# A change to a kernel

A Trainium2 kernel in Tile. Each change is traced through the code before it is run; then its result is given, and at the end why.

## The inputs

From the reference program:

~~~python
D_MODEL = 2048
BATCH = 1
SEQ = 256
DEPTH = 1
SSM_WIDTH = D_MODEL // 2
SSM_GROUP_CH = 16
SSM_GROUPS = SSM_WIDTH // SSM_GROUP_CH
SSM_STATE = 64
N_HEADS = 8
HEAD_DIM = 128
N_KV_HEADS = 2
GQA_GROUP = N_HEADS // N_KV_HEADS
ATTN_WIDTH = N_HEADS * HEAD_DIM
KV_WIDTH = N_KV_HEADS * HEAD_DIM
MIX_WIDTH = SSM_WIDTH + ATTN_WIDTH
N_IDX_HEADS = 16
IDX_DIM = 64
INDEX_TOPK = 256
Q_BLOCK = 128
D_FF = 5632
CONV_WIDTH = 3
LN_EPS = 1e-5
DEEPNORM_ALPHA = (2.0 * DEPTH) ** 0.25
DEEPNORM_BETA = (8.0 * DEPTH) ** -0.25
IN_SPLITS = (SSM_WIDTH, ATTN_WIDTH, KV_WIDTH, KV_WIDTH, N_IDX_HEADS * IDX_DIM, IDX_DIM, N_IDX_HEADS)
N_IN = sum(IN_SPLITS)
kernel_name = "hymba_s5_dsa_alibi_convffn_deepnorm"
_drawn_inputs = setup_inputs
def setup_inputs(seed: int = 0) -> dict:
    key = jax.random.key(seed)
    ks = jax.random.split(key, 24)
    f32 = jnp.float32
    L = DEPTH
    def nrm(k, shape, scale):
        return jax.random.normal(k, shape, f32) * scale
    n = jnp.arange(SSM_STATE, dtype=f32)
    G, P, HG = SSM_GROUPS, SSM_STATE, SSM_GROUP_CH
    return {
        "x": nrm(ks[0], (BATCH, SEQ, D_MODEL), 1.0),
        "w_in": nrm(ks[1], (L, D_MODEL, N_IN), D_MODEL ** -0.5),
        "ssm_a_re": -0.5 * jnp.exp(nrm(ks[2], (L, G, P), 0.02)),
        "ssm_a_im": math.pi * n + nrm(ks[3], (L, G, P), 0.02),
        "ssm_log_dt": jax.random.uniform(ks[4], (L, G), f32, math.log(1e-3), math.log(1e-1)),
        "ssm_b_re": nrm(ks[5], (L, G, P, HG), (2.0 * HG) ** -0.5),
        "ssm_b_im": nrm(ks[6], (L, G, P, HG), (2.0 * HG) ** -0.5),
        "ssm_c_re": nrm(ks[7], (L, G, HG, P), P ** -0.5),
        "ssm_c_im": nrm(ks[8], (L, G, HG, P), P ** -0.5),
        "ssm_d": nrm(ks[9], (L, G, HG), 1.0),
        "w_glu": nrm(ks[10], (L, SSM_WIDTH, SSM_WIDTH), SSM_WIDTH ** -0.5),
        "b_glu": nrm(ks[11], (L, SSM_WIDTH), 0.01),
        "w_out": nrm(ks[12], (L, MIX_WIDTH, D_MODEL), MIX_WIDTH ** -0.5 * DEEPNORM_BETA),
        "ln1_g": 1.0 + nrm(ks[13], (L, D_MODEL), 0.02),
        "ln1_b": nrm(ks[14], (L, D_MODEL), 0.02),
        "w_up": nrm(ks[15], (L, D_MODEL, D_FF), D_MODEL ** -0.5),
        "w_gate": nrm(ks[16], (L, D_MODEL, D_FF), D_MODEL ** -0.5),
        "conv_w": nrm(ks[17], (L, CONV_WIDTH, D_FF), CONV_WIDTH ** -0.5),
        "conv_b": nrm(ks[18], (L, D_FF), 0.01),
        "w_down": nrm(ks[19], (L, D_FF, D_MODEL), D_FF ** -0.5 * DEEPNORM_BETA),
        "ln2_g": 1.0 + nrm(ks[20], (L, D_MODEL), 0.02),
        "ln2_b": nrm(ks[21], (L, D_MODEL), 0.02),
    }
def setup_inputs(seed=0):
    import zlib
    import numpy as np
    out = dict(_drawn_inputs(seed))
    spreads = {}
    factors = {'ssm_a_re': 64.0,
     'ssm_a_im': 47.944,
     'ssm_log_dt': 50.008,
     'ssm_b_re': 64.0,
     'ssm_b_im': 64.0,
     'ssm_c_re': 64.0,
     'ssm_c_im': 64.0,
     'b_glu': 64.0,
     'conv_b': 8.0,
     'ln2_g': 8.271,
     'ln2_b': 7.952}
    for name, (base, spread) in spreads.items():
        noise = np.random.default_rng([zlib.crc32(name.encode()), seed]).standard_normal(out[name].shape)
        drawn = base * np.exp(spread * noise) if base else spread * noise
        out[name] = __import__('jax').numpy.asarray(drawn.astype(out[name].dtype))
    for name, factor in factors.items():
        out[name] = (out[name] * factor).astype(out[name].dtype)
    return out
~~~

## The kernel

This version passes the check below. Parts that the changes do not touch are left out, as marked.

~~~python
import math
from contextlib import ExitStack
import numpy as np
import concourse.bass as bass
import concourse.tile as tile
from concourse import mybir
from concourse._compat import with_exitstack
F32 = mybir.dt.float32
F32R = mybir.dt.float32r
I32 = mybir.dt.int32
AF = mybir.ActivationFunctionType
ALU = mybir.AluOpType
AX = mybir.AxisListType
PSUM = bass.MemoryType.PSUM
P = 128
S = 256
D = 2048
NF = 44
ALPHA = 2.0 ** 0.25
EPS = 1e-5
NEG = -1e30
OUT = -3e38
MAGIC = 1.5 * 2.0 ** 23
N_KEEP = 64
SCALE = 128.0 ** -0.5
WARM = 16
SSM_FROM = 6
LEAD = 5
LAG = 5
PACE = 4
BY_DMA = range(0)
PRM = {}
# ... lines 33 to 37 left out
NPRM = _o
CST = {}
# ... lines 40 to 44 left out
NCST = _o
CST_FIRST = CST["twice"][0]
def _constants():
    c = np.zeros((P, NCST), np.float32)
    def put(name, a):
        o, w = CST[name]
        c[:, o:o + w] = a
# ... lines 52 to 67 left out
def block_kernel(ctx: ExitStack, tc: tile.TileContext, x_t, x_n, prm_d, cst_d, ssm_d, w_u_d, w_in_d, w_kw_d, w_v_d,
                 w_glu_d, w_out_d, w_up_d, w_gate4_d, w_gate_d, w_down_d, ln_d, out_d):
    nc = tc.nc
    V, A, G, T = nc.vector, nc.scalar, nc.gpsimd, nc.tensor
    def pool(name, bufs=1, **kw):
        return tc.tile_pool(name=name, bufs=bufs, **kw)
    const = ctx.enter_context(pool("const"))
    wraw = ctx.enter_context(pool("wraw", 3))
    wh = ctx.enter_context(pool("wh", 4))
# ... lines 77 to 97 left out
    def load():
        src = halves[state["next"]]
        raw = wraw.tile([P, 1024], F32, name="raw")
        nc.sync.dma_start(out=raw[:, :src.shape[1]], in_=src)
        n = state["next"]
        raws.append((raw, src.shape[1], special.get(n), src if n in BY_DMA else None))
        state["next"] += 1
    def fetch():
        with tc.high_priority():
# ... lines 107 to 109 left out
            h = own[0]() if own else wh.tile([P, 1024], F32R, name="wh")
            A.activation(h[:, :w], raw[:, :w], AF.Copy)
            l = own[1]() if own else wl.tile([P, 1024], F32R, name="wl")
# ... lines 113 to 118 left out
    def next_half():
        while len(ready) < state["ahead"] and state["next"] < len(halves):
            fetch()
        return ready.pop(0)
    background = []
    def add_bg(gen, every):
        background.append([gen, every, 0])
    def pump():
        for job in list(background):
            job[2] += 1
            if job[2] >= job[1]:
                job[2] = 0
                if next(job[0], "end") == "end":
                    background.remove(job)
    def drain(gen=None):
        for job in list(background):
            if gen is None or job[0] is gen:
                for _ in job[0]:
                    pass
                background.remove(job)
    tables = []
    def in_turn(*args, **kw):
        if tables:
            with tc.issue_after(tables[-1]):
                ins = A.activation(*args, **kw)
        else:
            ins = A.activation(*args, **kw)
        tables.append(ins.ins)
    def split(h, l, src):
        A.activation(h, src, AF.Copy)
        V.tensor_sub(l, src, h.bitcast(F32))
    def mm3(out, lh, rh, start, stop):
        T.matmul(out, lhsT=lh[0], rhs=rh[0], start=start, stop=False)
        T.matmul(out, lhsT=lh[1], rhs=rh[0], start=False, stop=False)
        return T.matmul(out, lhsT=lh[0], rhs=rh[1], start=False, stop=stop).ins
    def act_tiles(what):
        return [ahl.tile([P, 4, 2, S], F32R, name=f"{what}{j}", tag=f"hl{j}") for j in range(4)]
    def both_parts(tiles):
        return [(t[:, :, 0, :], t[:, :, 1, :]) for t in tiles]
    def wide_half(out, half, tiles, kh):
        def passes(low):
            for k in range(8):
                r = tiles[(kh * 8 + k) // 4][:, k % 4]
                yield low, half[low][:, k * P:(k + 1) * P], r[:, 0] if low else r
        steps = list(passes(1)) + list(passes(0)) if kh else list(passes(0)) + list(passes(1))
        for i, (low, w, r) in enumerate(steps):
            ins = T.matmul(out[:, 0] if low else out, lhsT=w, rhs=r, start=kh == 0 and i == 0, stop=kh == 1 and i == 15)
        return ins.ins
    def add_parts(t, hi, lo):
        A.activation(t, lo, AF.Copy)
        V.tensor_tensor(t, t, hi, op=ALU.add)
    def kt_of(tiles, kt):
        h, l = tiles[kt // 4]
        return h[:, kt % 4, :], l[:, kt % 4, :]
    prm = const.tile([P, NPRM], F32, name="prm")
    cst = const.tile([P, NCST], F32, name="cst")
    pre = ctx.enter_context(ExitStack())
    proj = pre.enter_context(pool("proj"))
    tmp = ExitStack()
    at = ctx.enter_context(pool("att", side="right"))
    st = tmp.enter_context(pool("ssmt", side="right"))
    x_tiles = act_tiles("x")
    xt = both_parts(x_tiles)
    raw_b = st.tile([P, 2, 512], F32, name="raw_b", tag="t3")
    raw_c = proj.tile([P, 2, 512], F32, name="raw_c", tag="kv")
    xraw = [proj.tile([P, 1024], F32, name=f"xraw{j}", tag=("qi0", "qi1", "q0", "q1")[j]) for j in range(4)]
    def load_x(j, c=slice(0, 1024)):
        with tc.high_priority():
            nc.sync.dma_start(out=xraw[j][:, c], in_=x_t[:, j * 1024 + c.start:j * 1024 + c.stop])
            h, l = (t[:, c.start // S:c.stop // S] for t in xt[j])
            split(h, l, xraw[j][:, c].rearrange("p (a b) -> p a b", b=S))
    def load_some(t, src, lo, hi):
        nc.sync.dma_start(out=t[:, lo:hi], in_=src[:, lo:hi])
    first_loads = ExitStack()
    first_loads.enter_context(tc.manual_schedule(engines={mybir.EngineType.SP}))
    pieces = [slice(0, 512), slice(512, 1024)]
    def by_pieces(n):
        with tc.high_priority():
            raw, h, l = wraw.tile([P, 1024], F32, name="raw"), wh.tile([P, 1024], F32R, name="wh"), wl.tile([P, 1024], F32R, name="wl")
        ready.append((h, l))
        for c in pieces:
            yield
            with tc.high_priority():
                load_some(raw, halves[n], c.start, c.stop)
                split(h[:, c], l[:, c], raw[:, c])
    first_halves = [by_pieces(n) for n in range(3)]
    for g in first_halves:
        next(g)
    state["next"] = 3
    load_some(prm, prm_d, 0, PRM["d"][0])
    for c in pieces:
        load_x(0, c)
        next(first_halves[0], None)
    for g in first_halves[1:]:
        for _ in pieces:
            next(g, None)
    load_some(prm, prm_d, PRM["d"][0], NPRM)
    for c in pieces:
# ... lines 217 to 223 left out
    def pc(name, i=None):
        o, w = PRM[name]
        return prm[:, o:o + w] if i is None else prm[:, o + i:o + i + 1]
    def cc(name, i=None):
        o, w = CST[name]
        return cst[:, o:o + w] if i is None else cst[:, o + i:o + i + 1]
    ident = cc("ident")
    ps = pre.enter_context(pool("ps", space=PSUM))
    def acc_tile():
        return ps.tile([P, 512], F32, name="acc", bufs=2)
    def misc_tile():
        return ps.tile([P, 512], F32, name="misc", bufs=2)
    pb = ExitStack()
    psb = pb.enter_context(pool("psb", space=PSUM))
    warm = st.tile([P, 1024], mybir.dt.bfloat16, name="warm", tag="ustk")[:, :512]
    V.memset(warm, 1.0)
    wp = misc_tile()
    for _ in range(WARM):
        T.matmul(wp, lhsT=warm[:, :P], rhs=warm, start=True, stop=True)
    def ws_tile(evac, m=P):
        acc = acc_tile()[:m, :S]
        for kt in range(16):
            if kt % 8 == 0:
                half = next_half()
            c = (kt % 8) * m
            mm3(acc, (half[0][:, c:c + m], half[1][:, c:c + m]), kt_of(xt, kt), kt == 0, kt == 15)
            pump()
        with tc.high_priority():
            return evac(acc)
    evacs = []
    def proj_tile(name, t=None):
        if t is None:
            t = proj.tile([P, S], F32, name=name)
        evacs.append(ws_tile(lambda acc: A.activation(t, acc[:, :S], AF.Copy)).ins)
        return t
    def proj_four(name):
        t = proj.tile([P, 4, S], F32, name=name)
        return [proj_tile(name, t[:, i]) for i in range(4)]
    ut, yt, hs = [], [], {}
    def u_tile(ct, acc):
        t = proj.tile([P, 2, P], F32, name=f"u{ct}")
        A.activation(t.rearrange("p two k -> p k two"), acc.rearrange("p (k two) -> p k two", two=2), AF.Copy)
        ut.append(t)
    bu = psb.tile([P, 2, 2, 512], F32, name="bu")
    accs = [a[:, :S] for a in [acc_tile(), acc_tile()] + [bu[:, i, j] for i in range(2) for j in range(2)]]
    for n in range(12):
        q, pair = divmod(n, 3)
        half = next_half()
        if n == 5:
            load_some(cst, cst_d, 0, CST_FIRST)
            load_some(raw_b.rearrange("p a b -> p (a b)"), ssm_d[:, :1024], 0, 1024)
        if n == 7:
            load_some(raw_c.rearrange("p a b -> p (a b)"), ssm_d[:, 1024:], 0, 1024)
            load_some(cst, cst_d, CST_FIRST, NCST)
        for t in range(2):
            for k in range(4):
                c = slice((4 * t + k) * P, (4 * t + k + 1) * P)
                mm3(accs[2 * pair + t], (half[0][:, c], half[1][:, c]), kt_of(xt, 4 * q + k), q == 0 and k == 0, q == 3 and k == 3)
        if q == 3:
            with tc.high_priority():
                for t in range(2):
                    u_tile(2 * pair + t, accs[2 * pair + t])
    first_loads.close()
    sc = ExitStack()
    ssmc = sc.enter_context(pool("ssmc"))
    bt = ssmc.tile([P, 8, 2, 2, P], F32, name="bt")
    cbd = [ssmc.tile([P, 32, 32], F32, name=f"cbd{i}") for i in range(4)]
    dfull = ssmc.tile([P, 8, 4, 32], F32, name="dfull")
    f2 = ssmc.tile([P, 32], F32, name="f2")
    r2 = ssmc.tile([P, 32], F32, name="r2")
    tab = [ssmc.tile([P, 2, 512], F32, name=n) for n in ("cos0", "sin0")]
    def by_pair(out, a, bi, row):
        for s_ in range(2):
            for ch in range(4):
                i = bi * 8 + ch * 2 + s_
                ins = A.activation(out[:, s_, ch * 128:(ch + 1) * 128], row, AF.Copy, scale=a[:, i:i + 1])
        return ins.ins
    def angles(bi, c, s):
        by_pair(c, f2, bi, cc("iota"))
        V.tensor_scalar(s, c, MAGIC, MAGIC, op0=ALU.add, op1=ALU.subtract)
        V.tensor_tensor(c, c, s, op=ALU.subtract)
        in_turn(s, c, AF.Sin, scale=2.0 * math.pi)
        A.activation(c, c, AF.Abs)
        in_turn(c, c, AF.Sin, scale=-2.0 * math.pi, bias=cc("halfpi"))
        return tables[-1]
    small = [at.tile([P, w // 32, 32], F32, name=f"small{i}", tag=t, bufs=n)
             for t, w, n in (("rel", 512, 2), ("score", S, 2), ("kbdl", 512, 1)) for i in range(n)]
    small = [t[:, i] for t in small for i in range(t.shape[1])]
    def t32(dt=F32):
        t = small.pop(0)
        return t if dt == F32 else t.bitcast(dt)
    def tt(a, b, op, o=None):
        o = t32() if o is None else o
        V.tensor_tensor(o, a, b, op=op)
        return o
    def ts(a, s1, op0, s2=None, op1=None, o=None):
        o = t32() if o is None else o
        if op1 is None:
            V.tensor_scalar(o, a, s1, None, op0=op0)
        else:
            V.tensor_scalar(o, a, s1, s2, op0=op0, op1=op1)
        return o
    def stt(a, s, b, op0, op1, o=None):
        o = t32() if o is None else o
        V.scalar_tensor_tensor(o, a, s, b, op0=op0, op1=op1)
        return o
    def round_of(a, k):
        y = ts(a, k, ALU.mult)
        return ts(y, MAGIC, ALU.add, MAGIC, ALU.subtract, y)
    def exp_parts(a):
        a = ts(a, 88.0, ALU.min, -100.0, ALU.max)
# ... lines 335 to 344 left out
        V.tensor_scalar(two, n, 127.0, 8388608.0, op0=ALU.add, op1=ALU.mult)
# ... lines 346 to 361 left out
    sh = t32()
    in_turn(sh, tha, AF.Sin, scale=0.5)
    den = tt(tt(a_re, a_re, ALU.mult), tt(a_im, a_im, ALU.mult), ALU.add)
    rd = t32()
# ... lines 366 to 375 left out
    fr = tt(tt(tt(nr, a_re, ALU.mult), tt(ni, a_im, ALU.mult), ALU.add), rd, ALU.mult)
    fi = tt(tt(tt(ni, a_re, ALU.mult), tt(nr, a_im, ALU.mult), ALU.subtract), rd, ALU.mult)
    frs = tt(fr, sg, ALU.mult)
    fis = tt(fi, sg, ALU.mult)
# ... lines 380 to 382 left out
    def bc(a):
        return a.unsqueeze(2).broadcast_to([P, 32, 16])
    work = {}
    for what, u_, v_ in (("b", st.tile([P, 2, 32, 16], F32, name="uvB", tag="t5"), st.tile([P, 2, 32, 16], F32, name="oB", tag="t1a")),
                         ("c", proj.tile([P, 2, 32, 16], F32, name="uvC", tag="q0"), proj.tile([P, 2, 32, 16], F32, name="oC", tag="q1"))):
        work[what] = u_, [v_[:, 0], v_[:, 1]]
    def cmul(what, ra, xa, rb, xb, op, o=None):
        uv, free = work[what]
        V.tensor_tensor(uv[:, 0], xa, bc(ra), op=ALU.mult)
        V.tensor_tensor(uv[:, 1], xb, bc(rb), op=ALU.mult)
        if o is None:
            o = free.pop(0)
        V.tensor_tensor(o, uv[:, 0], uv[:, 1], op=op)
        return o
# ... lines 397 to 399 left out
    def blockdiag(dst, src):
        for g in range(2):
            ins = A.activation(dst[:, :, g * 16:g * 16 + 16], src, AF.Copy, scale=cc("mg", g))
        return ins.ins
    bbd = [st.tile([P, 32, 2, 32], F32, name=f"bbd{i}", tag=("cs", "t12b")[i]) for i in range(2)]
# ... lines 405 to 422 left out
    def direct():
# ... lines 424 to 432 left out
        for ct in range(8):
            for q in range(4):
                o = dp[32 * q:32 * q + 32, ct * 32:ct * 32 + 32]
                pr = ct * 4 + q
                T.matmul(o, lhsT=bbd[0][:, pr, 0, :], rhs=cbd[0][:, pr, :], start=True, stop=False)
                T.matmul(o, lhsT=bbd[1][:, pr, 0, :], rhs=cbd[1][:, pr, :], start=False, stop=True)
            yield
        dm = proj.tile([P, 8, 32], F32, name="dm", tag="kw")
        V.tensor_tensor(dm, cc("m32").unsqueeze(1).broadcast_to([P, 8, 32]),
                        pc("d").unsqueeze(2).broadcast_to([P, 8, 32]), op=ALU.mult)
        V.tensor_tensor(dm, dm, dp[:, :256].rearrange("p (a b) -> p a b", b=32), op=ALU.add)
        for q in range(4):
            A.activation(dfull[:, :, q, :], dm, AF.Copy, scale=cc("mq", q))
    def ssm_in(bi):
        ustk = st.tile([P, 2, 2, P], F32, name="ustk")
        for c in range(2):
            for h in range(2):
                for sd in range(2):
                    q = 2 * h + sd
                    for e in range(2):
                        r = 64 * sd + 32 * e
                        nc.sync.dma_start(out=ustk[r:r + 32, c, h, :], in_=ut[2 * bi + c][32 * q:32 * q + 32, 1 - e, :])
        def t4(name):
            return st.tile([P, 2, 512], F32, name=name)
        if bi == 0:
            c, s = tab
        else:
            cs = st.tile([P, 2, 2, 512], F32, name="cs")
            c, s = cs[:, 0], cs[:, 1]
            angles(bi, c, s)
        dec = t4("dec")
        with tc.issue_after(last_angle):
            by_pair(dec, r2, bi, cc("after0"))
        yield
        bu = psb.tile([P, 2, 2, 512], F32, name="bu")
        for c_ in range(2):
            for h in range(2):
                k = (c_ * 2 + h) * 128
                for sd in range(2):
                    r = slice(64 * sd, 64 * sd + 64)
                    for ri in range(2):
                        T.matmul(bu[:, sd, ri, k:k + 128], lhsT=bt[r, 2 * bi + c_, h, ri, :], rhs=ustk[r, c_, h, :],
                                 start=True, stop=True)
                        yield
        bre, bim = bu[:, :, 0, :], bu[:, :, 1, :]
        t3, t5 = t4("t3"), t4("t5")
        if bi % 2 == 0:
            t1, t2 = t4("t1a"), t4("t2a")
        else:
            t12 = st.tile([P, 2, 2, 512], F32, name="t12b")
            t1, t2 = t12[:, 0], t12[:, 1]
        V.tensor_tensor(t1, bre, c, op=ALU.mult)
        V.tensor_tensor(t2, bim, s, op=ALU.mult)
        V.tensor_tensor(t3, bim, c, op=ALU.mult)
        V.tensor_tensor(t5, bre, s, op=ALU.mult)
        V.tensor_tensor(t1, t1, t2, op=ALU.add)
        V.tensor_tensor(t3, t3, t5, op=ALU.subtract)
        fl = lambda t: t.rearrange("p q k -> p (q k)")
        V.tensor_tensor_scan(fl(t2), fl(dec), fl(t1), initial=0.0, op0=ALU.mult, op1=ALU.add)
        V.tensor_tensor_scan(fl(t5), fl(dec), fl(t3), initial=0.0, op0=ALU.mult, op1=ALU.add)
        V.tensor_tensor(t1, t2, c, op=ALU.mult)
        V.tensor_tensor(t3, t5, s, op=ALU.mult)
        V.tensor_tensor(t1, t1, t3, op=ALU.subtract)
        V.tensor_tensor(t2, t2, s, op=ALU.mult)
        V.tensor_tensor(t5, t5, c, op=ALU.mult)
        V.tensor_tensor(t2, t2, t5, op=ALU.add)
        hs[bi] = (t1, t2)
        yield
    def ssm_out(bi):
        hv = hs[bi]
        yp = misc_tile().rearrange("p (c e k) -> p c e k", c=2, e=2)
        for c_ in range(2):
            ct = 2 * bi + c_
            dd = st.tile([P, P], F32, name="dd")
            with tc.issue_after(last_angle):
                A.activation(dd, ident, AF.Copy, scale=pc("d", ct))
            for e in (1, 0):
                lead = dd if e else dfull[:, ct].rearrange("p a b -> p (a b)")
                T.matmul(yp[:, c_, e, :], lhsT=lead, rhs=ut[ct][:, e, :], start=True, stop=False)
                yield
                k1 = 1 - e
                for ri in range(2):
                    for q in range(4):
                        k = (c_ * 2 + q // 2) * 128
                        T.matmul(yp[32 * q:32 * q + 32, c_, e, k1:], lhsT=cbd[k1 * 2 + ri][:, ct * 4 + q, :],
                                 rhs=hv[ri][:, q % 2, k:k + 128 - k1], start=False, stop=ri == 1)
                    yield
        for c_ in range(2):
            y = proj.tile([P, S], F32, name=f"y{2 * bi + c_}", tag=f"u{2 * bi + c_}")
            A.activation(y.rearrange("p (k e) -> p e k", e=2), yp[:, c_], AF.Copy)
            yt.append(y)
        yield
    def ssm():
        yield from ssm_in(0)
        yield from direct()
        for bi in range(4):
            for _ in range(PACE):
                yield
            if bi < 3:
                yield from ssm_in(bi + 1)
            for _ in range(PACE):
                yield
            yield from ssm_out(bi)
    ssm_job = ssm()
    for ct in range(6, 8):
        if ct == SSM_FROM:
            add_bg(ssm_job, 1)
        ws_tile(lambda acc: u_tile(ct, acc))
    def index_four(name, low_tag):
        parts = [proj.tile([P, 4, S], F32R, name=name + n, tag=tag) for n, tag in (("h", name), ("l", low_tag))]
        tiles = [(parts[0][:, i], parts[1][:, i]) for i in range(4)]
        for h, l in tiles:
            ws_tile(lambda acc: split(h, l, acc[:, :S]))
        return tiles
    qit = index_four("qi0", "qi0l") + index_four("qi1", "q1")
    kw = proj.tile([P, S], F32, name="kw")[0:80]
    ws_tile(lambda acc: A.activation(kw, acc, AF.Copy), m=80)
    kbd = []
    wi = [proj.tile([P, 16], F32, name=f"wi{b}") for b in range(2)]
    nm = []
    def indexer():
        kp = misc_tile()
        T.matmul(kp[:, :S], lhsT=cc("twice")[0:64, :], rhs=kw[0:64, :], start=True, stop=True)
        kbd.append(st.tile([P, 2, S], F32R, name="kbdh", tag="ustk"))
        kbd.append(at.tile([P, 2, S], F32R, name="kbdl"))
        for e in range(2):
            own = cc("mg")[:, e:e + 1]
            A.activation(kbd[0][:, e], kp[:, :S], AF.Copy, scale=own)
            V.scalar_tensor_tensor(kbd[1][:, e], kp[:, :S], own, kbd[0][:, e].bitcast(F32), op0=ALU.mult, op1=ALU.subtract)
        kp = misc_tile()
        for b in range(2):
            T.transpose(kp[:, b * 128:b * 128 + 80], kw[:, b * 128:(b + 1) * 128], ident[0:80, 0:80])
        for b in range(2):
            A.activation(wi[b], kp[:, b * 128 + 64:b * 128 + 80], AF.Copy, scale=1.0 / 32.0)
        yield
        banks = psb.tile([P, 2, 2, 512], F32, name="ibanks", tag="bu")
        for b in range(2):
            w = 128 * (b + 1)
            score = at.tile([P, S], F32, name="score", bufs=2)
            for g in range(4):
                rel = []
                for hp in (2 * g, 2 * g + 1):
                    bank = banks[:, hp // 2 % 2, hp % 2]
                    out = bank[:, :2 * w].rearrange("p (e s) -> p e s", e=2)
                    (qh, ql), (kh, kl) = (t[:, b * 128:(b + 1) * 128] for t in qit[hp]), (t[:, :, 0:w] for t in kbd)
                    T.matmul(out, lhsT=qh, rhs=kh, start=True, stop=False)
                    T.matmul(out, lhsT=ql, rhs=kh, start=False, stop=False)
                    yield
                    T.matmul(out, lhsT=qh, rhs=kl, start=False, stop=True)
                    yield
                    t = at.tile([P, 512], F32, name="rel", bufs=2)
                    A.activation(t[:, :2 * w], bank[:, :2 * w], AF.Relu)
                    rel.append(t)
                for hp in (2 * g, 2 * g + 1):
                    for e in range(2):
                        hd = 2 * hp + e
                        V.scalar_tensor_tensor(score[:, :w], rel[hp % 2][:, e * w:(e + 1) * w],
                                               wi[b][:, hd:hd + 1], cc("cm")[:, S - w:] if hd == 0 else score[:, :w],
                                               op0=ALU.mult, op1=ALU.add)
            m8 = at.tile([P, 8], F32, name="m8", bufs=2)
            for r in range(N_KEEP // 8):
                V.max(m8, score[:, :w])
                V.match_replace(score[:, :w], m8, score[:, :w], OUT)
            V.tensor_scalar(score[:, :w], score[:, :w], OUT * 0.5, NEG, op0=ALU.is_gt, op1=ALU.mult)
            V.tensor_tensor(score[:, :w], score[:, :w], cc("nd")[:, S - w:], op=ALU.add)
            nm.append(score)
    index_job = indexer()
    add_bg(index_job, 1)
    kv = proj.tile([P, 4, S], F32, name="kv")
    kt_ = [proj_tile(f"k{c}", kv[:, c]) for c in range(2)]
    vt = [kv[:, 2 + b] for b in range(2)]
    accs = [acc_tile() for _ in range(2)]
    for n in range(4):
        half = next_half()
        for kt, b in [(kt, b) for kt in range(4) for b in range(2)] if n < 3 else [(kt, b) for b in range(2) for kt in range(4)]:
            c = kt * S
            xh, xl = kt_of(xt, 4 * n + kt)
            tk = slice(b * 128, (b + 1) * 128)
            mm3(accs[b][:, :S], (xh[:, tk], xl[:, tk]), (half[0][:, c:c + S], half[1][:, c:c + S]), n + kt == 0, n + kt == 6)
            pump()
            if n + kt == 6:
                with tc.high_priority():
                    A.activation(vt[b], accs[b][:, :S], AF.Copy)
    qt = proj_four("q0")
    drain(ssm_job)
    sc.close()
    post = pre.enter_context(pool("post"))
    class Attend:
        def __init__(self, c, b):
            self.c, self.b, self.w = c, b, 128 * (b + 1)
        def scores(self):
            c, b, w = self.c, self.b, self.w
            self.e4 = e4 = post.tile([P, 4, w], F32, name=f"e4{b}", bufs=2)
            self.mx = mx = post.tile([P, 4], F32, name="mx", bufs=4)
            nh = 512 // w
            for g0 in range(0, 4, nh):
                lp = misc_tile()
                for g in range(g0, g0 + nh):
                    T.matmul(lp[:, (g - g0) * w:(g - g0 + 1) * w], lhsT=qt[4 * c + g][:, b * 128:(b + 1) * 128],
                             rhs=kt_[c][:, 0:w], start=True, stop=True)
                for g in range(g0, g0 + nh):
                    hd = c * 4 + g
                    V.scalar_tensor_tensor(e4[:, g], lp[:, (g - g0) * w:(g - g0 + 1) * w], SCALE * 2.0 ** (hd + 1),
                                           nm[b][:, :w], op0=ALU.mult, op1=ALU.add)
            V.tensor_reduce(mx, e4, axis=AX.X, op=ALU.max)
            V.tensor_tensor(mx, mx, cc("nslope")[:, c * 4:c * 4 + 4], op=ALU.mult)
        def weights(self):
            e4 = self.e4
            sm = post.tile([P, 4], F32, name="sm", bufs=2)
            for g in range(4):
                in_turn(e4[:, g], e4[:, g], AF.Exp, scale=2.0 ** -(self.c * 4 + g + 1), bias=self.mx[:, g:g + 1],
                        accum_out=sm[:, g:g + 1])
            rs = post.tile([P, 4], F32, name="rs", bufs=2)
            V.reciprocal(rs, sm)
            for g in range(4):
                V.tensor_scalar(e4[:, g], e4[:, g], rs[:, g:g + 1], None, op0=ALU.mult)
        def turn(self):
            self.pt = []
            for sb in range(self.b + 1):
                tp = misc_tile()
                for g in range(4):
                    T.transpose(tp[:, g * 128:(g + 1) * 128], self.e4[:, g, sb * 128:(sb + 1) * 128], ident)
                t = post.tile([P, 512], F32, name="pt", bufs=3)
                A.activation(t, tp, AF.Copy)
                self.pt.append(t)
        def values(self):
            c, b = self.c, self.b
            op = misc_tile()
            for sb in range(b + 1):
                T.matmul(op, lhsT=vt[sb][:, c * 128:(c + 1) * 128], rhs=self.pt[sb], start=sb == 0, stop=sb == b)
            tk = slice(b * 128, (b + 1) * 128)
            h, l = mix[2 + c]
            split(h[:, :, tk], l[:, :, tk], op.rearrange("p (a b) -> p a b", a=4))
    a00, a10, a01, a11 = (Attend(c, b) for b in range(2) for c in range(2))
    yh4 = [st.tile([P, 4, S], F32R, name=f"yh{i}", tag=("t1a", "t2a")[i]) for i in range(2)]
    yl4 = [st.tile([P, 4, S], F32R, name=f"yl{i}", tag=("t3", "t5")[i]) for i in range(2)]
    yh, yl = ([t[i // 4][:, i % 4] for i in range(8)] for t in (yh4, yl4))
    mix = [None, None, (post.tile([P, 4, S], F32R, name="mixh"), post.tile([P, 4, S], F32R, name="mixl")), None]
    def glu_in():
        for i in range(8):
            with tc.issue_after(evacs[-1]):
                in_turn(yt[i], yt[i], AF.Gelu)
            split(yh[i], yl[i], yt[i])
            yield
    add_bg(glu_in(), 1)
    qt += proj_four("q1")
    drain()
    pb.close()
    pso = pre.enter_context(pool("pso", space=PSUM))
    hl_tiles = act_tiles("mix")
    hl = both_parts(hl_tiles)
    mix = [hl[0], hl[1], mix[2], hl[3]]
    def glu_products(acc, half, kts):
        for kt in kts:
            mm3(acc[:, :S], (half[0][:, kt * P:(kt + 1) * P], half[1][:, kt * P:(kt + 1) * P]), (yh[kt], yl[kt]),
                kt == 0, kt == 7)
    def glu_acc(nt):
        return pso.tile([P, 512], F32, name="glu", tag=("o00", "o01", "o10", "o11")[nt % 4])
    first_glu = [(glu_acc(nt), next_half()) for nt in range(2)]
    for some in (range(6), range(6, 8)):
        for acc, half in first_glu:
            glu_products(acc, half, some)
    for nt in range(8):
        h, l = mix[nt // 4]
        if nt < 2:
            acc = first_glu[nt][0]
        else:
            acc = glu_acc(nt)
            glu_products(acc, next_half(), range(8))
        sgm = post.tile([P, S], F32, name="sgm", bufs=2)
        in_turn(sgm, acc[:, :S], AF.Sigmoid, bias=pc("bglu", nt))
        V.tensor_tensor(sgm, sgm, yt[nt], op=ALU.mult)
        split(h[:, nt % 4, :], l[:, nt % 4, :], sgm)
# ... lines 706 to 709 left out
    tmp.close()
    zp = ctx.enter_context(pool("zp", side="right"))
    z = zp.tile([P, 2, D], F32, name="z")
    nc.sync.dma_start(out=z, in_=x_n)
    def root_ready(pl):
        t = pl.tile([P, 1], F32, name="root")
        in_turn(t, cc("eps"), AF.Sqrt)
    def mean_of(pl, stats_b):
        mv = pl.tile([P, 2], F32, name="mv", bufs=2)
        V.bn_aggr(mv, stats_b)
        ve = pl.tile([P, 1], F32, name="ve", bufs=2)
        V.tensor_scalar(ve, mv[:, 1:2], EPS, None, op0=ALU.add)
        return mv[:, 0:1], ve
    def root_of(pl, ve):
        sq = pl.tile([P, 1], F32, name="sq", bufs=2)
        in_turn(sq, ve, AF.Sqrt)
        return sq
    def rstd_steps(pl, ve, sq):
        y = pl.tile([P, 1], F32, name="yr", bufs=2)
        V.reciprocal(y, sq)
        yield y
        q = pl.tile([P, 1], F32, name="qr", bufs=2)
        V.scalar_tensor_tensor(q, y, ve, y, op0=ALU.mult, op1=ALU.mult)
        yield y
        V.tensor_scalar(q, q, -0.5, 1.5, op0=ALU.mult, op1=ALU.add)
        yield y
        V.tensor_tensor(y, y, q, op=ALU.mult)
        yield y
    def rstd_of(pl, ve, sq):
        return list(rstd_steps(pl, ve, sq))[-1]
    more = ExitStack()
    wxh = more.enter_context(pool("wxh", 5))
    wxl = more.enter_context(pool("wxl", 5))
    stats = post.tile([P, 2, 4, 6], F32, name="stats")
    def residual(b, db, acc):
        zs = z[:, b, db * 512:(db + 1) * 512]
        V.scalar_tensor_tensor(zs, zs, ALPHA, acc, op0=ALU.mult, op1=ALU.add)
        V.bn_stats(stats[:, b, db, :], zs)
    class Norm1:
        def __init__(self, b):
            self.b, self.tp = b, {}
        def cols(self, j):
            return z[:, self.b, j * 512:(j + 1) * 512]
        def factors(self):
            self.mean, self.ve = mean_of(post, stats[:, self.b])
        def centre(self):
            zs = self.cols(0)
            V.scalar_tensor_tensor(zs, zs, self.mean, ln10[:, 0], op0=ALU.subtract, op1=ALU.mult)
        def root(self):
            self.sq = root_of(post, self.ve)
        def scale(self, js):
            for j in js:
                zs = self.cols(j)
                if j == 0:
                    self.rstd = rstd_of(post, self.ve, self.sq)
                    V.scalar_tensor_tensor(zs, zs, self.rstd, ln10[:, 1], op0=ALU.mult, op1=ALU.add)
                else:
                    V.tensor_scalar(zs, zs, self.mean, self.rstd, op0=ALU.subtract, op1=ALU.mult)
        def turn(self, j):
            self.tp[j] = misc_tile()
            for k in range(4):
                T.transpose(self.tp[j][:, k * 128:(k + 1) * 128], self.cols(j)[:, k * 128:(k + 1) * 128], ident)
        def parts(self, j):
            src = self.tp.pop(j).rearrange("p (a b) -> p a b", a=4)
            if j:
                t = post.tile([P, 4, 128], F32, name="h1f", tag="pt", bufs=3)
                for k in range(4):
                    A.activation(t[:, k], src[:, k], AF.Identity, scale=pc("g1", 4 * j + k), bias=pc("b1", 4 * j + k))
                src = t
            tk = slice(self.b * 128, (self.b + 1) * 128)
            h, l = hl[j]
            split(h[:, :, tk], l[:, :, tk], src)
    def spare(i):
        if i % 11 < 5:
            return lambda: wxh.tile([P, 1024], F32R, name="wxh"), lambda: wxl.tile([P, 1024], F32R, name="wxl")
        n = i % 11 - 5
        return (lambda: proj.tile([P, 1024], F32R, name="wqh", tag=("qi0", "q0")[n]),
                lambda: proj.tile([P, 1024], F32R, name="wql", tag=("qi1", "q1")[n]))
    first = halves_before_spare
    for i in range(22):
        if i % 11 < 7:
            special[first + i] = spare(i)
    def rows_half(out, tiles, kt0, half, b, n):
        tk = slice(b * 128, (b + 1) * 128)
        for k in range(2):
            kt = kt0 + k
            h, l = kt_of(tiles, kt)
            w = slice(k * 512, (k + 1) * 512)
            mm3(out, (h[:, tk], l[:, tk]), (half[0][:, w], half[1][:, w]), kt == 0, kt == n - 1)
            pump()
    def row_banks(i):
        return [pso.tile([P, 512], F32, name=f"o{i}{b}") for b in range(2)]
    oacc = [row_banks(0), row_banks(1), [acc_tile() for _ in range(2)], None]
    a00.weights()
    a10.weights()
# ... lines 805 to 807 left out
    with tc.manual_schedule(engines={mybir.EngineType.PE}):
        for some in (range(4), range(4, 6), range(6, 8)):
            if 6 in some:
                root_ready(post)
                ln10 = proj.tile([P, 2, 512], F32, name="ln10", tag="kv")
                for i in range(2):
                    nc.sync.dma_start(out=ln10[:, i], in_=ln_d[i:i + 1, :512].broadcast_to([P, 512]))
                state["ahead"] = 10
            for db in range(3):
                for i in some:
                    half = next_half()
                    for b in range(2):
                        beside.get(unit, lambda: None)()
                        rows_half(oacc[db][b], mix, 2 * i, half, b, 16)
                        unit += 1
                if 7 in some:
# ... lines 824 to 827 left out
    def step(s, b):
        if b == 0:
            kept[s] = next_half()
        half = kept[s] if b == 0 else kept.pop(s)
        if s < 8:
            rows_half(oacc[3][b], mix, 2 * s, half, b, 16)
        else:
            rows_half(gacc[b], hl, 2 * (s - 8), half, b, 16)
    for s in range(8):
        state["ahead"] = max(11 - LEAD, min(10, 10 - s)) if s < 7 else 5
# ... lines 838 to 840 left out
    state["ahead"] = 1
    with tc.manual_schedule(engines={mybir.EngineType.DVE, mybir.EngineType.Activation, mybir.EngineType.PE}):
        n0, n1 = Norm1(0), Norm1(1)
        residual(0, 3, oacc[3][0])
        n0.factors()
        n0.root()
        n0.centre()
        n0.scale(range(4))
        fetch()
        step(3, 1)
# ... lines 851 to 864 left out
        n1.root()
        n1.scale((0, 1))
        fetch()
        step(8, 0)
        step(9, 0)
        n0.parts(3)
        n1.scale((2, 3))
        step(10, 0)
        n1.turn(0)
# ... lines 874 to 889 left out
    gate4 = [at.tile([P, 512], F32, name="gate4", tag="rel", bufs=2) for _ in range(2)]
    for b in range(2):
        A.activation(gate4[b], gacc[b], AF.Copy)
    h1t = hl_tiles
    more.close()
    pre.close()
    wx2 = ctx.enter_context(pool("wx2"))
    ff = ctx.enter_context(pool("ff"))
    lnp = ctx.enter_context(pool("lnp"))
    pe0 = ctx.enter_context(pool("pe0", space=PSUM))
    act = ff.tile([P, NF, S], F32, name="act")
    ln_t = {}
    def load_ln(which):
        for i, n in enumerate(("g", "b")):
            ln_t[n] = lnp.tile([P, D], F32, name=f"ln{n}")
            nc.sync.dma_start(out=ln_t[n], in_=ln_d[which * 2 + i:which * 2 + i + 1, :].broadcast_to([P, D]))
    with pool("pd", space=PSUM) as pd:
        for f in range(NF):
            pu = []
            for which in range(1 if f < 4 else 2):
                p = pd.tile([P, 2, S], F32, name=f"pd{which}", bufs=2)
                for kh in range(2):
                    last = wide_half(p, next_half(), h1t, kh)
                t = ff.tile([P, S], F32, name=f"sum{which}", bufs=2)
                add_parts(t, p[:, 0], p[:, 1])
                pu.append(t)
            if f < 4:
                if f % 2 == 0:
                    gt = pe0.tile([P, 2, S], F32, name="gt", tag=f"e0{f // 2}")
# ... lines 919 to 922 left out
            hc = ff.tile([P, S], F32, name="hc", bufs=2)
# ... lines 924 to 940 left out
    accs = [[pool_.tile([P, 512], F32, name=f"e{b}{db}") for db in range(4)] for b, pool_ in enumerate((pe0, pe1))]
    def spare2(i):
        if i < 2:
            room = []
            def high():
                room.append(ahl.tile([P, 2, 1024], F32R, name="wx", tag=f"hl{i + 2}"))
                return room[0][:, 0]
            return high, lambda: room.pop()[:, 1]
        return lambda: wx2.tile([P, 1024], F32R, name=f"wxh{i}"), lambda: wx2.tile([P, 1024], F32R, name=f"wxl{i}")
# ... lines 950 to 953 left out
    def act_split(f):
        if f < 1:
            h, l = (ff.tile([P, S], F32R, name=f"act{n}{f}") for n in "hl")
        else:
            slot, place = (f - 1) // 4, (f - 1) % 4
            if place == 0:
                parts[slot] = ahl.tile([P, 4, 2, S], F32R, name="acthl", tag=f"hl{slot % 2}")
            h, l = (parts[slot][:, place, i] for i in range(2))
        split(h, l, act[:, f, :])
        return h, l
    def down(f, b, db, hl, half):
        tk = slice(b * 128, (b + 1) * 128)
        w = slice((db % 2) * 512, (db % 2) * 512 + 512)
        mm3(accs[b][db], (hl[0][:, tk], hl[1][:, tk]), (half[0][:, w], half[1][:, w]), f == 0,
            f == (NF - 1 if (b, db) != (1, 3) else NF - LAG - 1))
    stats = ff.tile([P, 2, 8, 6], F32, name="stats2")
    root_ready(ff)
    def residual2(b, db, whole=True):
        zs = z[:, b, db * 512:(db + 1) * 512]
        V.scalar_tensor_tensor(zs, zs, ALPHA, accs[b][db], op0=ALU.mult, op1=ALU.add)
        for i in range(2 if whole else 0):
            V.bn_stats(stats[:, b, 2 * db + i, :], zs[:, i * 256:i * 256 + 256])
# ... lines 976 to 979 left out
        def cols(db):
            cs = slice(db * 512, (db + 1) * 512)
            return cs, z[:, b, cs]
# ... lines 983 to 995 left out
    def ln2_last(b):
# ... lines 997 to 1002 left out
        def first(c0, w):
            cs = slice(c0, c0 + w)
            V.scalar_tensor_tensor(z[:, b, cs], z[:, b, cs], mean, ln_t["g"][:, cs], op0=ALU.subtract, op1=ALU.mult)
        def store(cs):
            nc.sync.dma_start(out=out_d[b * 128:(b + 1) * 128, cs], in_=z[:, b, cs])
# ... lines 1008 to 1010 left out
        diag = ff.tile([P, P], F32, name="diag")
        V.tensor_scalar(diag, ident, rstd, None, op0=ALU.mult)
# ... lines 1013 to 1064 left out
    def ktiles(w):
        k, n = w.shape
        return c(w.reshape(k // P, P, n).transpose(1, 0, 2).reshape(P, -1))
    def pairs(a):
        return a.reshape(32, 2, 64, -1).transpose(1, 2, 0, 3).reshape(P, -1)
    prm = np.zeros((P, NPRM), np.float32)
    def put(name, a):
        o, w = PRM[name]
        prm[:, o:o + w] = a
# ... lines 1074 to 1094 left out
    def ftiles(w):
        return c(w.reshape(16, P, NF, P).transpose(2, 1, 0, 3).reshape(NF, P, 2048))
# ... lines 1097 to 1103 left out
def kernel(**inputs):
# ... lines 1105 to 1108 left out
    for name, a in _layout(inputs).items():
        arrays[f"in_{name}_dram"] = a
        args.append(nc.dram_tensor(f"in_{name}_dram", a.shape, mybir.dt.from_np(a.dtype), kind="ExternalInput").ap())
    args.append(nc.dram_tensor("out_0_dram", (S, D), F32, kind="ExternalOutput").ap())
# ... lines 1113 to 1117 left out
~~~

## The check

Each version is built for the chip and then run in the instruction-level simulator with its race detector on. The run must end, and the outputs must be finite and agree with the reference within bounds. A version can fail by a data race, a semaphore race, a deadlock, NaN or inf, wrong values, a read of memory that it has not written, or a refusal by the build. The simulator fills memory that was never written with NaN and refuses most reads of bytes that still belong to an earlier tile. Tile gives a tile its slot at its first write; tiles of one tag take their slots in the order in which the code first writes them, while other ready work may be reordered; a deadlock over slots is found when the kernel is built.

## Change 1, to the kernel above

~~~diff
--- before.py
+++ after.py
@@ -240,13 +240,14 @@
     wp = misc_tile()
     for _ in range(WARM):
         T.matmul(wp, lhsT=warm[:, :P], rhs=warm, start=True, stop=True)
+    last_mm = []
     def ws_tile(evac, m=P):
         acc = acc_tile()[:m, :S]
         for kt in range(16):
             if kt % 8 == 0:
                 half = next_half()
             c = (kt % 8) * m
-            mm3(acc, (half[0][:, c:c + m], half[1][:, c:c + m]), kt_of(xt, kt), kt == 0, kt == 15)
+            last_mm[:] = [mm3(acc, (half[0][:, c:c + m], half[1][:, c:c + m]), kt_of(xt, kt), kt == 0, kt == 15)]
             pump()
         with tc.high_priority():
             return evac(acc)
@@ -551,19 +552,12 @@
     wi = [proj.tile([P, 16], F32, name=f"wi{b}") for b in range(2)]
     nm = []
     def indexer():
-        kp = misc_tile()
-        T.matmul(kp[:, :S], lhsT=cc("twice")[0:64, :], rhs=kw[0:64, :], start=True, stop=True)
-        kbd.append(st.tile([P, 2, S], F32R, name="kbdh", tag="ustk"))
-        kbd.append(at.tile([P, 2, S], F32R, name="kbdl"))
         for e in range(2):
             own = cc("mg")[:, e:e + 1]
-            A.activation(kbd[0][:, e], kp[:, :S], AF.Copy, scale=own)
-            V.scalar_tensor_tensor(kbd[1][:, e], kp[:, :S], own, kbd[0][:, e].bitcast(F32), op0=ALU.mult, op1=ALU.subtract)
-        kp = misc_tile()
+            A.activation(kbd[0][:, e], kps[:, :S], AF.Copy, scale=own)
+            V.scalar_tensor_tensor(kbd[1][:, e], kps[:, :S], own, kbd[0][:, e].bitcast(F32), op0=ALU.mult, op1=ALU.subtract)
         for b in range(2):
-            T.transpose(kp[:, b * 128:b * 128 + 80], kw[:, b * 128:(b + 1) * 128], ident[0:80, 0:80])
-        for b in range(2):
-            A.activation(wi[b], kp[:, b * 128 + 64:b * 128 + 80], AF.Copy, scale=1.0 / 32.0)
+            A.activation(wi[b], kps[:, S + b * 128 + 64:S + b * 128 + 80], AF.Copy, scale=1.0 / 32.0)
         yield
         banks = psb.tile([P, 2, 2, 512], F32, name="ibanks", tag="bu")
         for b in range(2):
@@ -575,11 +569,11 @@
                     bank = banks[:, hp // 2 % 2, hp % 2]
                     out = bank[:, :2 * w].rearrange("p (e s) -> p e s", e=2)
                     (qh, ql), (kh, kl) = (t[:, b * 128:(b + 1) * 128] for t in qit[hp]), (t[:, :, 0:w] for t in kbd)
-                    T.matmul(out, lhsT=qh, rhs=kh, start=True, stop=False)
-                    T.matmul(out, lhsT=ql, rhs=kh, start=False, stop=False)
-                    yield
-                    T.matmul(out, lhsT=qh, rhs=kl, start=False, stop=True)
-                    yield
+                    for i, (q, k) in enumerate(((qh, kh), (ql, kh), (qh, kl))):
+                        with tc.issue_after(last_mm[0]):
+                            T.matmul(out, lhsT=q, rhs=k, start=i == 0, stop=i == 2)
+                        if i:
+                            yield
                     t = at.tile([P, 512], F32, name="rel", bufs=2)
                     A.activation(t[:, :2 * w], bank[:, :2 * w], AF.Relu)
                     rel.append(t)
@@ -596,21 +590,37 @@
             V.tensor_scalar(score[:, :w], score[:, :w], OUT * 0.5, NEG, op0=ALU.is_gt, op1=ALU.mult)
             V.tensor_tensor(score[:, :w], score[:, :w], cc("nd")[:, S - w:], op=ALU.add)
             nm.append(score)
+    kv = proj.tile([P, 4, S], F32, name="kv")
+    kt_ = [proj_tile("k0", kv[:, 0])]
+    kp = acc_tile()
+    T.matmul(kp[:, :S], lhsT=cc("twice")[0:64, :], rhs=kw[0:64, :], start=True, stop=True)
+    for b in range(2):
+        T.transpose(kp[:, S + b * 128:S + b * 128 + 80], kw[:, b * 128:(b + 1) * 128], ident[0:80, 0:80])
+    kps = at.tile([P, 512], F32, name="kps", tag="rel", bufs=2)
+    with tc.high_priority():
+        A.activation(kps[:, :S], kp[:, :S], AF.Copy)
+        for b in range(2):
+            bs = slice(S + b * 128, S + b * 128 + 80)
+            A.activation(kps[:, bs], kp[:, bs], AF.Copy)
+    while 3 not in hs:
+        next(ssm_job)
+    kbd.append(st.tile([P, 2, S], F32R, name="kbdh", tag="ustk"))
+    kbd.append(at.tile([P, 2, S], F32R, name="kbdl"))
     index_job = indexer()
-    add_bg(index_job, 1)
-    kv = proj.tile([P, 4, S], F32, name="kv")
-    kt_ = [proj_tile(f"k{c}", kv[:, c]) for c in range(2)]
+    add_bg(index_job, 5)
+    kt_ += [proj_tile("k1", kv[:, 1])]
     vt = [kv[:, 2 + b] for b in range(2)]
     accs = [acc_tile() for _ in range(2)]
     for n in range(4):
         half = next_half()
-        for kt, b in [(kt, b) for kt in range(4) for b in range(2)] if n < 3 else [(kt, b) for b in range(2) for kt in range(4)]:
+        for kt, b in [(kt, b) for kt in range(4) for b in range(2)] if 0 < n < 3 else [(kt, b) for b in range(2) for kt in range(4)]:
             c = kt * S
             xh, xl = kt_of(xt, 4 * n + kt)
             tk = slice(b * 128, (b + 1) * 128)
-            mm3(accs[b][:, :S], (xh[:, tk], xl[:, tk]), (half[0][:, c:c + S], half[1][:, c:c + S]), n + kt == 0, n + kt == 6)
+            last_mm[:] = [mm3(accs[b][:, :S], (xh[:, tk], xl[:, tk]), (half[0][:, c:c + S], half[1][:, c:c + S]),
+                              4 * n + kt == 0, 4 * n + kt == 15)]
             pump()
-            if n + kt == 6:
+            if 4 * n + kt == 15:
                 with tc.high_priority():
                     A.activation(vt[b], accs[b][:, :S], AF.Copy)
     qt = proj_four("q0")
~~~

### Trace

1. The diff, in order.
 - `ws_tile` stores the last instruction of each `mm3` in `last_mm`.
 - The head of `indexer` no longer makes its two `misc` tiles or their matmul and transposes. It reads `kps` instead. `kbdh` and `kbdl` are created outside it.
 - The three index matmuls per head pair sit under `tc.issue_after(last_mm[0])`, still with two yields.
 - `kv` and `k0` move ahead of the index job. `kp` is an `acc` tile (one bank of two). `kps` is [128, 512] in `att` tag `rel`. A `while 3 not in hs` loop is added. The job is pumped every 5 instead of every 1. `k1` comes after that.
 - The v loop uses another order for n = 0, sets `last_mm`, and writes its flags as `4 * n + kt`.

2. The v flags. Old start `n + kt == 0` holds only at (0,0), and so does `4 * n + kt == 0`. Old stop `n + kt == 6` holds only at (3,3), and 4*3+3 = 15 is the same trip. With n = 0 ordered by b, `accs[0]` gets kt 0..3, then `accs[1]` gets kt 0..3. They are two tiles, each with its own start. Values are unchanged.

3. Bounds and bits in `kp`. The matmul fills columns 0..255 with start and stop. The transposes fill 256..335 and 384..463, all inside 512 columns. The Trainium skill's PSUM page says a first matmul clears written-bits over the bank and not data, and nothing here accumulates later, so columns 0..255 survive. The copies into `kps` cover 0..255, 256..335 and 384..463. `wi` reads S+64..S+79 (320..335) and S+192..S+207 (448..463), all written by `A.activation(kps[:, bs], kp[:, bs], AF.Copy)`.

4. Operands of the new head. `V.scalar_tensor_tensor(kbd[1][:, e], kps[:, :S], own, kbd[0]...)` now has two SBUF tensor inputs and a pointer scalar, all starting at partition 0. There is no quadrant mismatch, and it is legal.

5. Can the `while` loop raise StopIteration? Yields up to `hs[3]`: `ssm_in(0)` gives 1+16+1 = 18, `direct` at least 8 (partly left out), bi=0 and bi=1 give 4+18+4+13 = 39 each, then 4+18. That is 126 plus any hidden ones. If the job is short of `hs[3]`, the loop advances it; if it has ended, `hs[3]` exists and the loop body is skipped. No exception either way.

6. Slots of `rel`. `kps` takes one of two, after the `small` tiles that held the tag. Its six readers are all in the head of the indexer, traced before the first `rel` tile is written. The first `rel` takes the other slot and the second takes the slot of `kps` after those readers. No cycle is visible here.

7. Slots of `acc` around `kp`: k0 in X, kp in Y, k1 in X after the k0 evacuation, `accs[0]` in Y after the `kps` copies, `accs[1]` in X after the k1 evacuation. Each wait looks backward in the code, so this closes.

8. Slower pumping: which tiles does the indexer read, and until when? `qit = index_four("qi0", "qi0l") + index_four("qi1", "q1")`. The second call's low parts are a `proj` tile with `tag="q1"`, and `proj` has bufs=1. `qit[4..7]` are its slices, read by the `(ql, kh)` matmuls. Later `proj_four("q1")` makes `t = proj.tile([P, 4, S], F32, name=name)`, whose default tag is the name, `q1`: the same single slot. Is every read of the low part traced before the first write of the new tile?

9. Yields of `indexer`. Call 1 runs the head. With head pairs numbered k = 8b + hp from 0 to 15, the first two matmuls of k run in call 2+2k and the third in call 3+2k. First trip k=0: calls 2 and 3. Middle k=8 (b=1, hp=0): calls 18 and 19. Last k=15 (b=1, hp=7): calls 32 and 33.

10. Pumps after `add_bg(index_job, 5)`. k1 gives 16. v gives 4*8 = 32, total 48. q0 gives 4*16 = 64, total 112, so call 22 has been made. `drain(ssm_job)` touches only the other job. The first q1 tile pumps 113..128, reaching call 25 at pump 125. Call 25 is the third matmul of k=11 (b=1, hp=3). Then the evacuation of this tile, `A.activation(t, acc[:, :S], AF.Copy)`, is the first write of the new `q1` tile.

11. Still untraced then are k=12..15, which read `qit[4..7]` for b=1, so they read the old tile in tag `q1`. The old tile is released only after all its accessors, including the `ql` matmul of call 32. The first q1 evacuation therefore waits for a matmul later in the code. In the old code, with every=1, the 33 calls ended inside the k and v pumps, so this wait did not look forward.

12. Could reordering let that matmul go ahead of the evacuation? Call 32 happens at pump 160. The q1 tiles pump 113..128, 129..144, 145..160, so pump 160 is the third tile at kt=15. `with tc.issue_after(last_mm[0])` puts the index matmul behind that tile's last projection matmul on the PE queue. The third tile's `acc` is a new `acc_tile()` of two slots; the first and second q1 tiles hold both. Its first write needs the first one's slot, released by the first q1 evacuation.

13. The cycle: first q1 evacuation → slot `q1` → index matmul k=15 reading the low part → issued after the third q1 tile's matmuls → `acc` slot → first q1 evacuation. `high_priority` on the evacuation cannot break it, as it is a slot dependency. Even k=14 (call 30, pump 150, third tile) closes the same loop.

14. Does anything left out change the count? `direct` and `ssm_in` affect only the other job, whose counter is separate. `fetch` does not pump within its printed lines, and the middle of it is unseen. The indexer would need to reach call 32 by pump 128, which every=5 does not allow. Calls through `drain()` come only after all four q1 tiles.

15. Remaining places. `kbdh` in tag `ustk` follows the last `ustk` of `ssm_in(3)`, created before it. `nm` holds both entries by `drain()`. `pb.close()` comes after the drain. Nothing earlier fails.

16. Weighing: values, flags, bounds and operands close. The shared `q1` slot with the slowed index job and the forced PE order makes a cycle on every schedule, and a slot deadlock is found while building. The forecast is a deadlock.

Verdict before the run: it deadlocks (chance of passing: 4 in 100).

### Result

The version deadlocked.

~~~text
DeadlockException: Deadlock detected!
Tile ln10_3723 (needed by I-3724, InstDMACopy from kernel.py::824) is waiting for a slot of tag 'kv' of pool 'proj' (bufs=1); all of that tag's slots are held by kv_1972.
Tile q1_2590 (needed by I-2682, InstActivation from kernel.py::258) is waiting for a slot of tag 'q1' (without tag= or offset=, a tile's tag is its name) of pool 'proj' (bufs=1); all of that tag's slots are held by qi1l_1449.
Tile acc_2758 (needed by I-2765, InstMatmult from kernel.py::151) is waiting for a slot of tag 'acc' (without tag= or offset=, a tile's tag is its name) of pool 'ps' (bufs=2); all of that tag's slots are held by acc_2591, acc_2683.
Tile wh_2800 (needed by I-2801, InstActivation from kernel.py::111) is waiting for a slot of tag 'wh' (without tag= or offset=, a tile's tag is its name) of pool 'wh' (bufs=4); all of that tag's slots are held by wh_2653, wh_2686, wh_2725, wh_2761.
Tile raw_2931 (needed by I-2932, InstDMACopy from kernel.py::101) is waiting for a slot of tag 'raw' (without tag= or offset=, a tile's tag is its name) of pool 'wraw' (bufs=3); all of that tag's slots are held by raw_2798, raw_2835, raw_2866.
If the tiles on a line above must be live at the same time, raise bufs= for their tag or give some of them another tag.
  line 1123, in kernel: with tile.TileContext(nc, schedule_with_timeline_sim=True) as tc:
~~~

## Trying a fix

Step 13's cycle is the message: `q1_2590` waits for `qi1l_1449`, and `acc_2758`, the third q1 tile's, waits for `acc_2591` and `acc_2683`. The rate 5 sets it off; at 4, call 32, the last `ql` reader, comes at pump 128, before the first q1 evacuation.

~~~diff
--- before.py
+++ after.py
@@ -608,5 +608,5 @@
     kbd.append(at.tile([P, 2, S], F32R, name="kbdl"))
     index_job = indexer()
-    add_bg(index_job, 5)
+    add_bg(index_job, 4)
     kt_ += [proj_tile("k1", kv[:, 1])]
     vt = [kv[:, 2 + b] for b in range(2)]
~~~

Pumps 16 + 32 + 64 + 16 make 128, and 128 / 4 = 32 calls, so every reader of the low part is traced before the first q1 evacuation. Call 33 reads only `qh` and `kl`, whose slots are not retaken until after `drain()`. The margin is nil: one miscounted pump restores the cycle. A second fault hidden by the deadlock is possible, but slots and bounds of the other moved lines look sound. Chance of passing: 88 in 100.

The patched version passed the check.

The pass confirms that rate 4 removes the cycle; the patched version was not run on a chip. It cures the fault for the check, adds no order, and gives up a little of the slower pumping. "one miscounted pump restores the cycle" is false: call 32 at pump 129 falls in the second q1 tile, which has an `acc` slot; the counted cycle needs the third, from pump 145. The shared tag `q1` remains the place to separate.

## Why change 1 failed

The rule that decides the case comes from the message and the code: a slot is freed only after every accessor of its tile, so a read that is forced behind work which itself needs that slot closes a cycle. Before the change, `add_bg(index_job, 1)` reached call 32 at pump 32, before any q1 evacuation, and the index matmuls had no `issue_after`.

On a chip. The build stops while the instructions are being ordered, so no program exists and nothing reaches a chip.

The trace in hindsight. The forecast of a deadlock was right, and by the real cause; steps 8 to 13 decided it. Step 14 asks for call 32 by pump 128, which is sufficient but stricter than the counted cycle: that one needs a low-part read in the third q1 tile or later, from pump 145 on. The count in step 5 rests on the partly unseen `direct`, though its conclusion does not, and step 14 on the partly unseen `fetch`. The first result left the values, flags and operands of steps 2 to 4 untested, since the build stopped; the pass of the patched version bears them out.

To carry over. When a background job is pumped less often and its matmuls are tied behind the current ones, count the pump at which its last read of each single-slot tile is traced. Compare that with the first write of the next tile of the same tag. A read traced after that write closes a cycle only where it is forced behind work that itself waits for the write.
